# A change to a kernel

A Trainium2 kernel in raw Bass for eight cores. Each change is traced through the code before it is run; then its result is given, and at the end why.

## The inputs

From the reference program:

~~~python
D_MODEL = 2048
BATCH = 8
SEQ = 2048
DEPTH = 1
CHUNK = 64
N_MEM = 256
EPS = 1e-6
SB_HEAD_DIM = 128
SB_WIDTH = D_MODEL // 2
SB_HEADS = SB_WIDTH // SB_HEAD_DIM
SB_BLOCK = 128
SSM_INNER = D_MODEL // 2
SSM_HEAD_DIM = 64
SSM_HEADS = SSM_INNER // SSM_HEAD_DIM
SSM_GROUPS = 4
SSM_STATE = 128
SSM_CONV = 4
SSM_CHUNK = CHUNK
CONV_DIM = SSM_INNER + 2 * SSM_GROUPS * SSM_STATE
MIX_WIDTH = SB_WIDTH + SSM_INNER
IN_PROJ_DIM = 3 * SB_WIDTH + SSM_INNER + CONV_DIM + SSM_HEADS
MEM_HEADS = 4
MEM_HEAD_DIM = 128
MEM_WIDTH = MEM_HEADS * MEM_HEAD_DIM
D_FF = ((8 * D_MODEL // 3 + 127) // 128) * 128
kernel_name = "hybrid_sb_ssd_macaron_memory_layer"
def setup_inputs(seed: int = 0) -> dict:
    key = jax.random.key(seed)
    ks = iter(jax.random.split(key, 40))
    f32 = jnp.float32
    L = DEPTH
    def normal(shape, scale):
        return scale * jax.random.normal(next(ks), shape, f32)
    def gain(dim):
        return 1.0 + 0.05 * jax.random.normal(next(ks), (L, dim), f32)
    def ffn_params():
        return (gain(D_MODEL), normal((L, D_MODEL, D_FF), D_MODEL ** -0.5),
                normal((L, D_MODEL, D_FF), D_MODEL ** -0.5), normal((L, D_FF, D_MODEL), D_FF ** -0.5),
                gain(D_MODEL))
    x = normal((BATCH, SEQ, D_MODEL), 1.0)
    mem = normal((BATCH, N_MEM, D_MODEL), 1.0)
    f1 = ffn_params()
    mix_pre = gain(D_MODEL)
    w_in = normal((L, D_MODEL, IN_PROJ_DIM), D_MODEL ** -0.5)
    conv_w = normal((L, SSM_CONV, CONV_DIM), SSM_CONV ** -0.5)
    conv_b = normal((L, CONV_DIM), 0.01)
    dt0 = jnp.exp(jax.random.uniform(next(ks), (L, SSM_HEADS), f32, np.log(1e-3), np.log(1e-1)))
    dt_bias = dt0 + jnp.log(-jnp.expm1(-dt0))
    a_log = jnp.log(jax.random.uniform(next(ks), (L, SSM_HEADS), f32, 1.0, 16.0))
    d_skip = 1.0 + 0.05 * jax.random.normal(next(ks), (L, SSM_HEADS), f32)
    sb_norm = gain(SB_WIDTH)
    ssm_norm = gain(SSM_INNER)
    w_out = normal((L, MIX_WIDTH, D_MODEL), MIX_WIDTH ** -0.5)
    mix_post = gain(D_MODEL)
    mem_pre = gain(D_MODEL)
    mem_kv_norm = gain(D_MODEL)
    w_mq = normal((L, D_MODEL, MEM_WIDTH), D_MODEL ** -0.5)
    w_mkv = normal((L, D_MODEL, 2 * MEM_WIDTH), D_MODEL ** -0.5)
    w_mo = normal((L, MEM_WIDTH, D_MODEL), MEM_WIDTH ** -0.5)
    mem_post = gain(D_MODEL)
    f2 = ffn_params()
    return {"x": x, "mem": mem,
            "ffn1_pre": f1[0], "ffn1_wg": f1[1], "ffn1_wu": f1[2], "ffn1_wd": f1[3], "ffn1_post": f1[4],
            "mix_pre": mix_pre, "w_in": w_in, "conv_w": conv_w, "conv_b": conv_b, "dt_bias": dt_bias,
            "a_log": a_log, "d_skip": d_skip, "sb_norm": sb_norm, "ssm_norm": ssm_norm, "w_out": w_out,
            "mix_post": mix_post, "mem_pre": mem_pre, "mem_kv_norm": mem_kv_norm, "w_mq": w_mq,
            "w_mkv": w_mkv, "w_mo": w_mo, "mem_post": mem_post,
            "ffn2_pre": f2[0], "ffn2_wg": f2[1], "ffn2_wu": f2[2], "ffn2_wd": f2[3], "ffn2_post": f2[4]}
~~~

## The kernel

This version passes the check below. Parts that the changes do not touch are left out, as marked.

~~~python
import numpy as np
from contextlib import ExitStack
import concourse.bass as bass
import concourse.mybir as mybir
from concourse.bass_utils import run_bass_kernel_spmd
F32 = mybir.dt.float32
BF16 = mybir.dt.bfloat16
AF = mybir.ActivationFunctionType
ALU = mybir.AluOpType
AX = mybir.AxisListType
S = 2048
D = 2048
# ... lines 13 to 50 left out
    def mark(self, *key):
        self.n += self.step
        if self.sem is None:
            assert key not in self.count, (self.name, key)
            self.count[key] = self.n
        assert self.count[key] == self.n, (self.name, key)
        return self.sem, self.step
    def at(self, *key):
        return (self.sem, 1) if self.sem is None else (self.sem, self.count[key])
class Counting:
    def then_inc(self, sem, n):
        return self
class Eng:
    def __init__(self, e):
        self.e, self.seen = e, {}
    def wait_ge(self, sem, value):
        if self.e is not None and self.seen.get(id(sem), 0) < value:
            self.e.wait_ge(sem, value)
            self.seen[id(sem)] = value
    def wait_all(self, pairs):
        for sem, value in pairs:
            self.wait_ge(sem, value)
    def matmul(self, out, lhsT, rhs, start, stop, open_group=False):
        if self.e is None:
            return Counting()
        if open_group:
            return self.e.matmul(out, lhsT=lhsT, rhs=rhs, start=start, stop=stop, skip_group_check=True)
        return self.e.matmul(out, lhsT=lhsT, rhs=rhs, start=start, stop=stop)
    def transpose(self, out, in_, ident):
        return Counting() if self.e is None else self.e.transpose(out, in_, ident)
    def activation(self, out, in_, func, **kw):
        return Counting() if self.e is None else self.e.activation(out=out, in_=in_, func=func, **kw)
    def copy(self, out, in_):
        return Counting() if self.e is None else self.e.copy(out=out, in_=in_)
    def mul(self, out, in_, mul):
        return Counting() if self.e is None else self.e.mul(out=out, in_=in_, mul=mul)
    def tensor_copy(self, out, in_):
        return Counting() if self.e is None else self.e.tensor_copy(out=out, in_=in_)
    def tensor_tensor(self, out, in0, in1, op):
        return Counting() if self.e is None else self.e.tensor_tensor(out=out, in0=in0, in1=in1, op=op)
    def tensor_scalar(self, out, in0, s1, op0):
        if self.e is None:
            return Counting()
        return self.e.tensor_scalar(out=out, in0=in0, scalar1=s1, scalar2=None, op0=op0)
    def stt(self, out, in0, scalar, in1, op0, op1):
        if self.e is None:
            return Counting()
        return self.e.scalar_tensor_tensor(out=out, in0=in0, scalar=scalar, in1=in1, op0=op0, op1=op1)
# ... lines 99 to 101 left out
        return Counting() if self.e is None else self.e.reciprocal(out=out, in_=in_)
    def reduce_max(self, out, in_):
        return Counting() if self.e is None else self.e.reduce_max(out=out, in_=in_, axis=AX.X)
    def dma_start(self, out, in_):
        return Counting() if self.e is None else self.e.dma_start(out=out, in_=in_)
# ... lines 107 to 109 left out
    def add(self, g):
        self.q.append(g)
        return g
# ... lines 113 to 120 left out
        while any(x is g for x in self.q):
# ... lines 122 to 132 left out
class K:
# ... lines 134 to 152 left out
        self.P, self.A = self.sig("pe_done", 1), self.sig("act_done", 1)
        self.V, self.G = self.sig("dve_done", 1), self.sig("pool_done", 1)
    def sig(self, name, step=16):
        if name not in self.sigs:
            self.sigs[name] = Sig(name, step)
        return self.sigs[name]
# ... lines 159 to 168 left out
        self.ones_b = self.cb[:, 384:512]
# ... lines 170 to 172 left out
        self.nw = sb("nw", [128, 128], F32)
# ... lines 174 to 178 left out
        self.stg = [sb("stg%d" % i, [128, TT], F32) for i in range(4)]
        self.sq = [sb("sq%d" % i, [128, TT], BF16) for i in range(3)]
        self.rstd = sb("rstd", [128, TT], F32)
        self.rstd2 = sb("rstd2", [128, TT], F32)
        self.sg = [sb("sg%d" % i, [128, 512], F32) for i in range(3)]
        self.BIG = sb("BIG", [128, NFC * TT], BF16)
        self.psall = st.enter_context(nc.psum_tensor("ps", [128, 4096], F32))
        self.ps = [self.psall[:, i * 512:(i + 1) * 512] for i in range(8)]
# ... lines 187 to 212 left out
    def L(self, s):
        return self.sig("ld_stg%d" % s)
# ... lines 215 to 242 left out
    def act_start(self, e):
        w = self.w
        st2 = self.rstd[:, 128:256]
# ... lines 246 to 280 left out
        self.bank = {b: [] for b in range(8)}
# ... lines 282 to 309 left out
        self.bank[7] = [self.V.at("pw2")]
# ... lines 311 to 324 left out
                e.tensor_copy(out=self.nw[:], in_=self.ps[7][:, 0:128]).then_inc(*self.V.mark("nw"))
# ... lines 326 to 416 left out
    def sp_pre(self, e, tag, hi, h, la=2):
        for dc in range(la):
# ... lines 419 to 421 left out
        for dc in range(16):
# ... lines 423 to 434 left out
    def dve_pre(self, e, tag, wi, dst, ready, la=2):
        if la > 2:
            yield
        for dc in range(16):
# ... lines 439 to 443 left out
    def idle(self, n):
        for _ in range(n):
            yield
# ... lines 447 to 449 left out
        for t2 in range(2):
# ... lines 451 to 457 left out
    def act_rstd(self, e, tag, rbuf, src, pb, name, free):
        e.wait_all(free)
        for t2 in range(2):
            e.wait_ge(*self.P.at(src, tag, 15, t2))
            e.activation(out=rbuf[:, t2 * 512:(t2 + 1) * 512], in_=self.ps[pb + t2], func=AF.Ln, bias=EPS, scale=1.0 / D
                         ).then_inc(*self.A.mark(name + "ln", tag, t2))
        e.wait_ge(*self.A.at(name + "ln", tag, 1))
        e.activation(out=rbuf[:], in_=rbuf[:], func=AF.Exp, scale=-0.5).then_inc(*self.A.mark(name, tag))
    def sp_post(self, e, tag, hin, hout, h, final=False):
        for dc in range(-1, 16):
            if dc + 1 < 16:
                n = dc + 1
                s1 = (2 * n) % 4
# ... lines 471 to 481 left out
            s1 = (2 * dc) % 4
# ... lines 483 to 498 left out
    def dve_post(self, e, tag, wi, final=False):
        for dc in range(16):
            s1 = (2 * dc) % 4
            e.wait_ge(*self.L(s1).at("y", tag, dc))
            e.wait_ge(*self.A.at("r", tag))
            e.wait_ge(*self.A.at("nwh", 7))
            e.stt(out=self.stg[s1][:], in0=self.stg[s1][:], scalar=self.nw[:, wi * 16 + dc:wi * 16 + dc + 1], in1=self.rstd[:],
                  op0=ALU.mult, op1=ALU.mult).then_inc(*self.V.mark("pn", tag, dc))
            e.wait_ge(*self.V.at("pn", tag, dc))
            e.wait_ge(*self.L(s1 + 1).at("r", tag, dc))
            e.tensor_tensor(out=self.stg[s1][:], in0=self.stg[s1][:], in1=self.stg[s1 + 1][:], op=ALU.add
                            ).then_inc(*self.V.mark("res", tag, dc))
            if final:
                e.wait_ge(*self.P.at("otr", tag, dc, 0))
                e.tensor_copy(out=self.stg[s1 + 1][:, 0:512], in_=self.ps[6]).then_inc(*self.V.mark("fo", tag, dc))
# ... lines 514 to 516 left out
    def act_post(self, e, tag, lag, final=False, free=(), r2free=()):
        for dc in range(16):
            s1 = (2 * dc) % 4
            e.wait_ge(*self.V.at("res", tag, dc))
            if final:
                e.wait_ge(*self.P.at("otr", tag, dc, 1))
                e.copy(out=self.stg[s1 + 1][:, 512:1024], in_=self.ps[7]).then_inc(*self.A.mark("fo", tag, dc))
# ... lines 524 to 528 left out
    def act_rq(self, e, tag, dc, lag, src, free):
        if dc == 0:
            e.wait_all(free)
        back = 3 if lag == 2 else 1
        if dc >= back:
            e.wait_ge(*self.P.at("rst", tag, dc - back, 1))
        e.activation(out=self.ring(dc, lag), in_=src, func=AF.Square).then_inc(*self.A.mark("rq", tag, dc))
    def pe_post(self, e, tag, lag, final=False):
        for dc in range(16):
            if final:
                s1 = (2 * dc) % 4
                for q4 in range(2):
                    e.wait_all(self.bank[6 + q4])
                    e.wait_ge(*self.V.at("res", tag, dc))
                    for j in range(4):
                        jj = q4 * 4 + j
                        ins = e.transpose(self.ps[6 + q4][:, j * 128:(j + 1) * 128], self.stg[s1][:, jj * 128:(jj + 1) * 128],
                                          self.ident_f)
                    ins.then_inc(*self.P.mark("otr", tag, dc, q4))
                    self.bank[6 + q4] = [(self.A if q4 else self.V).at("fo", tag, dc)]
            elif dc >= lag:
                self.pe_rstat(e, tag, dc - lag, lag)
            yield
        if not final:
            for dc in range(16 - lag, 16):
                self.pe_rstat(e, tag, dc, lag)
    def pe_rstat(self, e, tag, dc, lag):
        for t2 in range(2):
            if dc == 0:
                e.wait_all(self.bank[6 + t2])
            e.wait_ge(*self.A.at("rq", tag, dc))
            e.matmul(self.ps[6 + t2], self.ones_b, self.ring(dc, lag)[:, t2 * 512:(t2 + 1) * 512], dc == 0, dc == 15
                     ).then_inc(*self.P.mark("rst", tag, dc, t2))
            if dc == 15:
                self.bank[6 + t2] = [self.A.at("r2ln", tag, t2)]
    def pool_ffn(self, e, n, h, base, before):
# ... lines 565 to 575 left out
        for dp in range(8):
            b = (base + 90 + 6 * dp) % 12
# ... lines 578 to 584 stand in the diff
            bg.finish(pre)
        for g, fc0, nf in groups():
            b = (base + 6 * g) % 12
# ... lines 588 to 594 stand in the diff
                        if fc == 0:
                            e.wait_ge(*xready(kc))
# ... lines 597 to 603 left out
                        if kc + 8 * pb in places:
# ... lines 605 to 608 left out
        bg.step(self.rate(n, h, 42))
        if host is not None:
            bg.finish(host)
        yield
        for dc in range(16):
# ... lines 614 to 638 left out
    def act_ffn(self, e, bg, n, h, pre, last_post, sgfree, sqfree, rfree, host=None):
# ... lines 640 to 642 left out
        for fc in range(NFC):
# ... lines 644 to 655 left out
        for dc in range(16):
# ... lines 657 to 666 left out
    def act_evac(self, e, tag, dc, src, sqfree):
        k = self.sgi(dc, 0)
        e.wait_ge(*self.P.at(*src, 0))
        if dc * 2 >= 3:
            j = dc * 2 - 3
            e.wait_ge(*self.sig("st_sg%d" % k).at(tag, j // 2, j % 2))
            e.wait_ge(*self.A.at("sq", tag, j // 2, j % 2))
        else:
            e.wait_ge(*self.V.at("ht", tag[1], tag[2], 42, 1))
        e.copy(out=self.sg[k][:], in_=self.ps[(dc % 2) * 2]).then_inc(*self.A.mark("ev", tag, dc))
        q = self.sq[dc % 2]
        for t2 in range(2):
# ... lines 679 to 685 left out
    def dve_ffn(self, e, bg, n, h, pre, last_post, htfree, host=None):
# ... lines 687 to 689 left out
        for fc in range(NFC):
# ... lines 691 to 701 left out
        for dc in range(16):
# ... lines 703 to 719 left out
    def sp_ffn(self, e, bg, n, h, pre, last_post, host=None):
# ... lines 721 to 723 left out
        for fc in range(NFC):
# ... lines 725 to 733 left out
        for dc in range(16):
# ... lines 735 to 788 left out
        for ti in range(2):
# ... lines 790 to 807 left out
    def pe_tok(self, e, name, ti, ct, tb, W, n, free, tick=None):
# ... lines 809 to 818 left out
        self.bank[b] = [free]
    def pe_inproj1(self, e, bg, preA, add_preB):
        n, i = 0, 0
        for ti in range(2):
# ... lines 823 to 890 left out
        for ti in range(2):
# ... lines 892 to 931 left out
        ti, ch = divmod(u, 16)
# ... lines 933 to 950 left out
        e.copy(out=self.evv[u % 2], in_=self.ps[b]).then_inc(*self.A.mark("v", ti, ct, tb))
    def dve_inproj1(self, e, bg, preA, add_preB):
        for ti in range(2):
# ... lines 954 to 1000 left out
        for ti in range(2):
# ... lines 1002 to 1047 left out
    PLAN = [("v", 0, 1), ("v", 1, 1)] + [("qk", g, ti) for ti in range(2) for g in range(4)]
# ... lines 1049 to 1097 left out
    def in2_before(self, i):
# ... lines 1099 to 1102 left out
        kind, g, ti = self.PLAN[i - 2]
        return [self.P.at("v", 1, g, 7) if kind == "v" else self.P.at("qk", ti, g * 4 + 3, 1)]
    def pool_in2(self, e, i):
        if i < len(self.PLAN):
            kind, g, ti = self.PLAN[i]
# ... lines 1108 to 1135 left out
        for i, (kind, g, ti) in enumerate(self.PLAN):
# ... lines 1137 to 1142 left out
    def pe_inproj2(self, e):
# ... lines 1144 to 1146 left out
        for i, (kind, g, ti) in enumerate(self.PLAN):
# ... lines 1148 to 1156 left out
            for j in range(4):
                ch = g * 4 + j
                b0 = (ch % 2) * 2
                for kc in range(16):
                    for t2 in range(2):
# ... lines 1162 to 1165 left out
                        if kc == 15:
                            ins.then_inc(*self.P.mark("qk", ti, ch, t2))
# ... lines 1168 to 1174 left out
    def act_inproj2(self, e):
# ... lines 1176 to 1178 left out
        e.wait_ge(*self.P.at("rst", ("f", 1, 1), 15, 1))
        for i, (kind, g, ti) in enumerate(self.PLAN):
            for x in range(8 if kind == "v" else 4):
# ... lines 1182 to 1185 left out
                else:
                    ch, u = g * 4 + x, ti * 16 + g * 4 + x
                    if u >= 3:
                        e.wait_ge(*self.sig("st_qk%d" % (u % 3)).at(u - 3))
                    for t2 in range(2):
                        e.wait_ge(*self.P.at("qk", ti, ch, t2))
                        e.copy(out=self.ev2[u % 3][:, t2 * 512:(t2 + 1) * 512], in_=self.ps[(ch % 2) * 2 + t2]
                               ).then_inc(*self.A.mark("qk", ti, ch, t2))
# ... lines 1194 to 1196 left out
    def dve_inproj2(self, e):
# ... lines 1198 to 1200 left out
        e.wait_ge(*self.P.at("rst", ("f", 1, 1), 15, 1))
        e.wait_ge(*self.sig("ld_sel").at(2))
        e.tensor_scalar(out=self.nsel[0:48, :], in0=self.sel[0:48, :], s1=-1.0, op0=ALU.mult).then_inc(*self.V.mark("nsel"))
        for i, (kind, g, ti) in enumerate(self.PLAN):
            for x in range(8 if kind == "v" else 4):
                for _ in range(16 if kind == "v" else 32):
# ... lines 1207 to 1209 left out
    def sp_inproj2(self, e):
        self.part1_gone(e)
        e.wait_ge(*self.V.at("res", ("f", 1, 1), 15))
        e.dma_start(out=self.rstd[:], in_=self.w["ssm_norm"].to_broadcast([128, 1024])).then_inc(*self.sig("ld_ssmw").mark(0))
        for s in range(4):
            e.wait_all(self.slot[s])
        self.sp_ssd_load(e, 0)
        self.sp_ssd_load(e, 1)
# ... lines 1218 to 1223 stand in the diff
                if kind == "v":
                    self.sp_v(e, 1, g, x)
                else:
# ... lines 1227 to 1229 left out
                    e.wait_ge(*self.A.at("qk", ti, ch, 1))
                    e.dma_start(out=dst[r0:r0 + 128, ti * TT:(ti + 1) * TT], in_=self.ev2[u % 3]
                                ).then_inc(*self.sig("st_qk%d" % (u % 3)).mark(u))
# ... lines 1233 to 1261 left out
        P, A, V, G = self.P, self.A, self.V, self.G
# ... lines 1263 to 1344 left out
        P, A, V, G = self.P, self.A, self.V, self.G
# ... lines 1346 to 1379 left out
        P, A, V, G = self.P, self.A, self.V, self.G
# ... lines 1381 to 1475 left out
    def pool_ssd(self, e):
        P, A, V, G = self.P, self.A, self.V, self.G
        h64, g3 = self.h64, self.g3
        for what, a in self.ssd_order():
# ... lines 1480 to 1491 left out
            elif what == "D2":
# ... lines 1493 to 1500 left out
                e.tensor_tensor(out=g3(self.Mh[i]), in0=g3(self.dec[i]), in1=cb3, op=ALU.mult).then_inc(*G.mark("Mh", a))
            elif what == "fin0":
# ... lines 1503 to 1510 left out
                else:
                    e.wait_ge(*self.sig("st_sg0").at(("f", 1, 1), *self.last_sg(0)))
                    e.wait_ge(*P.at("rst", ("f", 1, 1), 15, 1))
                e.tensor_tensor(out=h64(self.sg[0][:]), in0=h64(self.xtk[s][:, hs]),
                                in1=self.bc16[:, 32 + hb * 8:40 + hb * 8].rearrange("p (h o) -> p h o", o=1).to_broadcast([128, 8, 64]),
                                op=ALU.mult).then_inc(*G.mark("xs", c, hb))
                if 0 < c < 15:
                    e.wait_ge(*V.at("prevb", c - 1, hb))
                    e.tensor_tensor(out=h64(self.prevT[:, hs]), in0=h64(self.prevT[:, hs]), in1=self.bcol(self.cdec, c, hb * 8, 8, 64),
                                    op=ALU.mult).then_inc(*G.mark("pd", c, hb))
            elif what == "fin2":
# ... lines 1522 to 1527 left out
                e.tensor_tensor(out=Y, in0=Y, in1=self.szc[s][:, hs], op=ALU.mult).then_inc(*G.mark("Ym", c, hb))
    def last_sg(self, k):
        return max((dc, t2) for dc in range(16) for t2 in range(2) if self.sgi(dc, t2) == k)
# ... lines 1531 to 1545 left out
        self.qt0, self.kt0 = [xt(0), xt(1)], [xt(2), xt(3)]
        self.vt0 = self.XT[:, 4:6, :].rearrange("p c t -> p (c t)").rearrange("p (c d) -> p c d", d=256)
# ... lines 1548 to 1558 left out
    def sb_tiles(self, p):
        hp, tt, sb = self.steps[p]
        return (self.qt0, self.kt0, self.vt0) if p < 12 else (self.qth[hp % 2], self.kth, self.vh)
# ... lines 1562 to 1571 left out
    def sp_q(self, e, h, hp, qt):
        for x in range(2):
            r0 = (hp * 2 + x) * 128
            e.dma_start(out=qt[x], in_=self.sc["qT"][r0:r0 + 128, h * TT:(h + 1) * TT]
                        ).then_inc(*self.sig(self.q_sig(h, hp, x)).mark(h, hp))
    def sp_kv(self, e, hp, c, n, dst, name, kt, vt):
        for x in range(2):
            r0 = (hp * 2 + x) * 128
            e.dma_start(out=kt[x][:, dst * 128:(dst + n) * 128], in_=self.sc["kT"][r0:r0 + 128, c * 128:(c + n) * 128]
                        ).then_inc(*self.sig("ld_k%d%s" % (x, name)).mark(hp))
# ... lines 1582 to 1596 stand in the diff
            self.sp_q(e, 0, 1, self.qth[1])
            self.sp_kv(e, 1, 0, 8, 0, "A1", self.kth, self.vh)
            self.sp_q(e, 0, 2, self.qth[0])
            self.sp_kv(e, 2, 0, 8, 8, "A2", self.kth, self.vh)
            return
        hp, tt, sb = self.steps[p - 1]
        kv = lambda q, g: self.sp_kv(e, q, 4 * g, 4, 4 * g, "B%d" % g, self.kth, self.vh)
        if (tt, sb) == (0, 0) and hp:
            e.wait_ge(*self.P.at("av", p - 1))
            if hp == 1:
                self.sp_q(e, 0, 3, self.qth[1])
                self.sp_kv(e, 3, 0, 8, 0, "A3", self.kth, self.vh)
            else:
                self.sp_q(e, 1, hp - 2, self.qth[hp % 2])
                for g in ((3, 2) if hp == 2 else (1, 0)):
                    kv(0, g)
        if tt >= 2 and hp < 3 and (tt, sb) in ((3, 12), (2, 8), (2, 4), (2, 0)):
            e.wait_ge(*self.P.at("av", p - 1))
            if tt == 2 and sb == 0 and hp < 2:
                self.sp_q(e, 1, hp + 2, self.qth[hp % 2])
            kv(hp + 1, sb // 4)
    def ssd_gone(self, e):
        e.wait_ge(*self.P.at("yT", 15))
# ... lines 1620 to 1625 stand in the diff
        else:
            e.wait_ge(*self.P.at("mq", 0, 3, 1))
# ... lines 1628 to 1784 left out
    def dve_ob(self, e, p):
# ... lines 1786 to 1794 left out
        for x in range(2):
            u = 2 * o + x
            e.wait_ge(*(self.V.at("sa", u - 1) if u % 16 else self.V.at("sa0", u // 16)))
            e.tensor_tensor(out=self.osq, in0=self.ob[:, x, :], in1=self.ob[:, x, :], op=ALU.mult).then_inc(*self.V.mark("os", u))
# ... lines 1799 to 1812 left out
    def yst_free(self, e, tag, dc, t2):
        ring = 4 if tag == ("m", 1) else 3
        g = dc * 2 + t2 - ring
        if g >= 0:
            e.wait_ge(*self.yst_at(tag, g // 2, g % 2))
            e.wait_ge(*self.A.at("sq", tag, g // 2, g % 2))
# ... lines 1819 to 1829 left out
    def act_raw(self, e, tag, g):
        dc, t2 = divmod(g, 2)
        e.wait_ge(*self.V.at("ev", tag, dc, t2))
        if dc >= 2:
            e.wait_ge(*self.V.at("sta", tag, dc - 2, t2))
        elif g == 0:
            if tag[0] == "o":
                e.wait_ge(*self.P.at("rsum", tag[1], 1))
            else:
                e.wait_ge(*self.P.at("st", ("o", tag[1]), 15, 1))
            if tag == ("m", 1):
                e.wait_ge(*self.P.at("mpT", 1, 7))
        e.activation(out=self.sq[dc % 2][:, t2 * 512:(t2 + 1) * 512], in_=self.yst(tag, dc, t2)[0], func=AF.Square
                     ).then_inc(*self.A.mark("sq", tag, dc, t2))
    def dve_raw(self, e, tag, src, g, bank):
        dc, t2 = divmod(g, 2)
        e.wait_ge(*self.P.at(*src, dc, t2))
        self.yst_free(e, tag, dc, t2)
        e.tensor_copy(out=self.yst(tag, dc, t2)[0], in_=self.ps[bank]).then_inc(*self.V.mark("ev", tag, dc, t2))
    def dve_sta(self, e, tag, g):
        dc, t2 = divmod(g, 2)
        acc = self.stat(tag)[:, t2 * 512:(t2 + 1) * 512]
        s = self.sq[dc % 2][:, t2 * 512:(t2 + 1) * 512]
        e.wait_ge(*self.A.at("sq", tag, dc, t2))
        if dc == 0:
            if tag == ("m", 1):
                e.wait_ge(*self.V.at("qm", 1, 3, 1))
            elif self.before(tag):
                e.wait_ge(*self.A.at("stb", self.before(tag)))
            e.tensor_copy(out=acc, in_=s).then_inc(*self.V.mark("sta", tag, dc, t2))
        else:
            e.wait_ge(*self.V.at("sta", tag, dc - 1, t2))
            e.tensor_tensor(out=acc, in0=acc, in1=s, op=ALU.add).then_inc(*self.V.mark("sta", tag, dc, t2))
    def sp_raw(self, e, tag, g):
        dc, t2 = divmod(g, 2)
        h = tag[1]
        buf, name = self.yst(tag, dc, t2)
# ... lines 1867 to 1900 stand in the diff
        e.copy(out=self.sq[0][:], in_=self.stat(tag)).then_inc(*self.A.mark("stb", tag))
        yield
        yield
        self.act_rstd(e, tag, self.rstd, "st", b, "r", free)
        yield
    def pe_sum(self, e, tag, b):
        yield
        e.wait_ge(*self.A.at("stb", tag))
        for t2 in range(2):
            e.wait_all(self.bank[b + t2])
            e.matmul(self.ps[b + t2], self.ones_b, self.sq[0][:, t2 * 512:(t2 + 1) * 512], True, True).then_inc(*self.P.mark("st", tag, 15, t2))
# ... lines 1912 to 1916 left out
    def pe_wout(self, e, h):
        tag, banks, b = ("o", h), self.obanks(h), 4 if h else 6
        yield
        e.wait_ge(*self.A.at("ssb", h))
        for t2 in range(2):
            e.wait_all(self.bank[b + t2])
            e.matmul(self.ps[b + t2], self.ones_b, self.sq[0][:, t2 * 512:(t2 + 1) * 512], True, True).then_inc(*self.P.mark("rsum", h, t2))
            self.bank[b + t2] = [self.A.at("rsln", h, t2)]
        yield
        yield from self.idle(10)
        for dc in range(16):
# ... lines 1928 to 1931 left out
            for t2 in range(2):
                bk = banks[(dc * 2 + t2) % len(banks)]
                e.wait_all(self.bank[bk])
                for k, fc in enumerate(list(range(8, 16)) + list(range(8))):
                    if dc == 0 and t2 == 0:
                        e.wait_ge(*(self.sig("ld_mixs%d" % (fc - 8)).at(h) if fc >= 8 else self.V.at("wp", h, fc)))
# ... lines 1938 to 1940 left out
                    if k % 4 == 3:
# ... lines 1942 to 1949 stand in the diff
        e.wait_ge(*self.V.at("sa", 15 + 16 * h))
        if h:
            e.wait_ge(*self.P.at("st", ("m", 0), 15, 1))
        e.copy(out=self.sq[0][:], in_=self.ssacc).then_inc(*self.A.mark("ssb", h))
# ... lines 1954 to 1957 left out
        for t2 in range(2):
            e.wait_ge(*self.P.at("rsum", h, t2))
            e.activation(out=self.rstd2[:, t2 * 512:(t2 + 1) * 512], in_=self.ps[b + t2], func=AF.Ln, bias=EPS, scale=1.0 / 1024
                         ).then_inc(*self.A.mark("rsln", h, t2))
        e.wait_ge(*self.A.at("rsln", h, 1))
        e.activation(out=self.rstd2[:], in_=self.rstd2[:], func=AF.Exp, scale=-0.5).then_inc(*self.A.mark("rsb", h))
        yield from self.idle(10)
        yield from self.act_raws(e, tag, 4)
        yield from self.act_sum(e, tag, b, [self.V.at("pn", ("m", 0), 15)] if h else [self.V.at("yn", 15)])
    def dve_wout(self, e, h):
# ... lines 1968 to 1973 left out
        for k in range(8):
            e.wait_ge(*self.L(k % 4).at("wp", h, k))
# ... lines 1976 to 1980 left out
            e.stt(out=self.XT[:, k, :], in0=self.stg[k % 4][:], scalar=self.pw2[:, k:k + 1], in1=self.rstd2[:], op0=ALU.mult, op1=ALU.mult
                  ).then_inc(*self.V.mark("wp", h, k))
# ... lines 1983 to 2001 left out
    def sp_wp(self, e, h, k):
        s = k % 4
        e.wait_all(self.slot[s])
        e.dma_start(out=self.stg[s][:], in_=self.sc["oT_raw"][k * 128:(k + 1) * 128, h * TT:(h + 1) * TT]).then_inc(*self.L(s).mark("wp", h, k))
# ... lines 2006 to 2008 left out
    def pe_memory(self, e, h):
        P, A, V = self.P, self.A, self.V
# ... lines 2011 to 2013 left out
        for m in range(4):
            for t2 in range(2):
                e.wait_all(self.bank[b0 + t2])
                for kc in range(16):
                    if m == 0 and t2 == 0:
                        e.wait_ge(*V.at("xw", ("o", h), kc))
# ... lines 2020 to 2027 left out
        for k in range(9):
# ... lines 2029 to 2057 left out
            if k < 8:
# ... lines 2059 to 2061 left out
                for j in range(8):
                    ins = e.transpose(pTb[:, j * 128:(j + 1) * 128], self.pn[h][k % 2][:, j * 128:(j + 1) * 128], self.ident_b)
# ... lines 2064 to 2067 left out
        for dc in range(16):
            for t2 in range(2):
# ... lines 2070 to 2072 left out
                    ins = e.matmul(self.ps[b0 + t2], self.Wo[h][:, m, dc * 128:(dc + 1) * 128], self.omT3[h][:, m, t2 * 512:(t2 + 1) * 512],
                                   m == 0, m == 3)
# ... lines 2075 to 2082 stand in the diff
        b0, h4, s = self.hbank(h), self.h4, self.s4
        yield from self.idle(33)
        sc4 = h4(self.psall[:, b0 * 512:b0 * 512 + 1024])
        for k in range(9):
            if k:
# ... lines 2088 to 2090 left out
                e.copy(out=self.pT[h], in_=self.ps[b0].bitcast(BF16)).then_inc(*A.mark("mpT", h, k - 1))
# ... lines 2092 to 2108 left out
        yield from self.act_sum(e, ("m", h), b0, [self.V.at("pn", ("o", h), 15)])
    def dve_memory(self, e, h):
        P, A, V = self.P, self.A, self.V
        b0, h4, s = self.hbank(h), self.h4, self.s4
        for g in range(9):
            if g:
                m, t2 = divmod(g - 1, 2)
                e.wait_ge(*P.at("mq", h, m, t2))
                e.wait_ge(*A.at("r2", ("o", h)))
                e.tensor_tensor(out=self.qTm3[h][:, m, t2 * 512:(t2 + 1) * 512], in0=self.ps[b0 + t2],
                                in1=self.rstd2[:, t2 * 512:(t2 + 1) * 512], op=ALU.mult).then_inc(*V.mark("qm", h, m, t2))
            yield from self.idle(4 if g < 8 else 1)
        sc4 = h4(self.psall[:, b0 * 512:b0 * 512 + 1024])
        for k in range(9):
            yield
            yield
            if k < 8:
# ... lines 2126 to 2130 left out
                e.tensor_scalar(out=s[:, 4:8], in0=s[:, 0:4], s1=-(128.0 ** -0.5), op0=ALU.mult).then_inc(*V.mark("mmx", h, k))
# ... lines 2132 to 2152 left out
    def sp_memory(self, e, h):
# ... lines 2154 to 2158 left out
        yield from self.idle(3)
    def blk(self, tag, dc):
        if tag == ("o", 0):
            b = 4 + dc % 4
            return self.Wa[:, b * 2048:(b + 1) * 2048].bitcast(F32)
        c = 5 + 2 * (dc % 4) if tag == ("o", 1) else 2 * dc if dc < 12 else 27 + 2 * (dc - 12)
        return self.BIG[:, c * TT:(c + 2) * TT].bitcast(F32)
    def sp_post2_load(self, e, tag, hin, n):
        h, s = tag[1], n % 4
        cols = slice(h * TT, (h + 1) * TT)
        e.wait_all(self.slot[s])
        for t2 in range(2):
            e.wait_ge(*self.yst_at(tag, n, t2))
        e.dma_start(out=self.stg[s][:], in_=self.yraw[n * 128:(n + 1) * 128, cols]).then_inc(*self.L(s).mark("y", tag, n))
        self.slot[s] = [self.V.at("res", tag, n)]
        if tag == ("m", 0):
            if n == 0:
                e.wait_ge(*self.P.at("av", len(self.steps) - 1))
                e.wait_ge(*self.A.at("ssb", 1))
                for x in range(2):
                    e.wait_ge(*self.sig("st_ob%d" % x).at(15))
        elif n >= 4:
            e.wait_ge(*self.sig("st_b%d" % s).at(2, n - 4, h))
            e.wait_ge(*self.A.at("rq", tag, n - 4))
            e.wait_ge(*self.V.at("xw", tag, n - 4))
        elif h:
            e.wait_ge(*self.V.at("pre", "f2A", 15))
            e.wait_ge(*self.h_at(3, 2 + n, 0))
            e.wait_ge(*self.h_at(3, 3 + n, 0))
        else:
            e.wait_ge(*self.P.at("o", 0, 15, 1))
# ... lines 2190 to 2229 stand in the diff
            e.wait_ge(*self.V.at("res", src, dc))
            e.stt(out=dst[:, dc, :], in0=self.blk(src, dc), scalar=self.nw[:, wi * 16 + dc:wi * 16 + dc + 1],
                  in1=self.rstd2[:], op0=ALU.mult, op1=ALU.mult).then_inc(*self.V.mark("pre", tag, dc))
            yield
    def paced(self, gen, n):
        for _ in gen:
            yield from self.idle(n)
# ... lines 2237 to 2248 stand in the diff
            yield from self.dve_wout(e, 0)
        yield from self.paced(self.dve_post2(e, ("o", h), 3, self.mx(h), 4), 1)
        yield from self.dve_memory(e, h)
    def sp_host(self, e, h):
        if h == 0:
            yield from self.sp_wout(e, 0)
# ... lines 2255 to 2265 stand in the diff
        bg.add(self.dve_post2(e, ("m", 0), 5))
        for k, _ in enumerate(self.dve_wout(e, 1)):
            self.wout2_step(bg, k)
    def sp_wout2(self, e, bg):
        bg.add(self.sp_post2(e, ("m", 0), 2, 3))
# ... lines 2271 to 2279 stand in the diff
        tile = lambda i, after: self.pool_w(e, ("o", i), self.wtile(i), 4, wo[:, (i % 4) * 512:(i % 4 + 1) * 512], 512, after)
        left = lambda i: [self.P.at("o", i // 4, (i % 4) * 4 + 3, 1)]
        for i in range(2):
            tile(i, [self.P.at("qk", 1, 11 + 4 * i, 1)])
# ... lines 2284 to 2297 left out
    def pool_mq1(self, e):
        e.wait_ge(*self.V.at("pre", "f2A", 15))
        for dc in range(16):
# ... lines 2301 to 2305 left out
    def lay_mem(self):
# ... lines 2307 to 2318 left out
        self.pn = [[wb(6, 1)[:, i * 1024:(i + 1) * 1024] for i in range(2)], [self.sq[i][:] for i in range(2)]]
# ... lines 2320 to 2325 left out
    def sp_memkv(self, e):
        for mb in range(2):
            for half in range(2):
                cs = slice(half * 1024, (half + 1) * 1024)
                e.wait_all(self.slot[half])
                e.dma_start(out=self.stg[half][:], in_=self.mem[mb * 128:(mb + 1) * 128, cs]).then_inc(*self.L(half).mark("m", mb))
                e.wait_all(self.slot[2 + half])
# ... lines 2333 to 2338 stand in the diff
            yield
        yield from self.idle(4 + 12 + 2 + 1)
# ... lines 2341 to 2346 stand in the diff
                e.wait_ge(*self.L(half).at("m", mb))
                if mb or half:
                    e.wait_ge(*A.at("msq", mb - 1 + half, 1 - half))
                else:
                    e.wait_ge(*P.at("rst", ("f", 1, 0), 15, 1))
                e.activation(out=self.sq[2][:], in_=self.stg[half][:], func=AF.Square, accum_out=ss[:, half:half + 1]).then_inc(*A.mark("msq", mb, half))
# ... lines 2353 to 2359 left out
            e.copy(out=self.mT3[:, 8:16, mb * 128:(mb + 1) * 128], in_=self.ps[7].bitcast(BF16).rearrange("p (c m) -> p c m", m=128)).then_inc(*A.mark("mT", mb))
            yield
        for h in range(4):
            if h % 2:
                e.wait_ge(*P.at("km", h))
                e.copy(out=self.kTm[:, h * 256:(h + 1) * 256], in_=self.ps[7][:, 0:256]).then_inc(*A.mark("km", h))
            yield
        yield from self.idle(12)
        yield
        e.wait_ge(*P.at("vm", 1))
        e.copy(out=self.vm[:, 512:1024], in_=self.ps[7]).then_inc(*A.mark("vm", 1))
        yield
        yield
# ... lines 2373 to 2378 stand in the diff
            e.tensor_tensor(out=ss[:, 2:3], in0=ss[:, 0:1], in1=ss[:, 1:2], op=ALU.add).then_inc(*V.mark("mss", mb))
            e.wait_ge(*A.at("mrs", mb))
            for half in range(2):
                e.wait_ge(*self.L(half).at("m", mb))
                e.wait_ge(*self.L(2 + half).at("m", mb))
# ... lines 2384 to 2386 left out
                e.stt(out=self.mnb[:, half * 1024:(half + 1) * 1024], in0=self.stg[half][:], scalar=ss[:, 3:4], in1=self.stg[2 + half][:],
                      op0=ALU.mult, op1=ALU.mult).then_inc(*V.mark("mnb", mb, half))
# ... lines 2389 to 2398 left out
        yield from self.idle(12)
# ... lines 2400 to 2402 left out
        yield
# ... lines 2404 to 2409 stand in the diff
            for q8 in range(2):
# ... lines 2411 to 2432 left out
        yield from self.idle(12)
        e.wait_ge(*self.w_at(8, "kv", 1))
        for mb in range(2):
# ... lines 2436 to 2459 left out
        fc = (n - 4) * 2
# ... lines 2461 to 2475 left out
    def act_fin(self, e, dc):
# ... lines 2477 to 2480 left out
        e.copy(out=pl[0], in_=self.ps[(dc % 2) * 2]).then_inc(*self.A.mark("ev", tag, dc))
        for t2 in range(2):
            e.wait_ge(*(self.V if t2 else self.A).at("ev", tag, dc))
            e.wait_ge(*self.P.at("st", tag if dc >= 2 else ("f", 2, 0), dc - 2 if dc >= 2 else dc + 14, t2))
            e.activation(out=self.sq[dc % 2][:, t2 * 512:(t2 + 1) * 512], in_=pl[t2], func=AF.Square).then_inc(*self.A.mark("sq", tag, dc, t2))
# ... lines 2486 to 2510 left out
        for dc in range(16):
# ... lines 2512 to 2522 left out
        for dc in range(16):
# ... lines 2524 to 2533 left out
        for dc in range(16):
# ... lines 2535 to 2543 left out
        P = self.P
# ... lines 2545 to 2557 left out
        bg = Bg()
        self.pe_start(e)
        bg.add(self.pe_phase0(e))
        pre = None
# ... lines 2562 to 2572 left out
        pre = bg.add(self.idle(16))
# ... lines 2574 to 2582 left out
        P, A, V = self.P, self.A, self.V
        bg = Bg()
# ... lines 2585 to 2587 left out
        pre = None
# ... lines 2589 to 2599 left out
        pre = bg.add(self.idle(16))
# ... lines 2601 to 2609 left out
        P, A, V = self.P, self.A, self.V
        bg = Bg()
# ... lines 2612 to 2614 left out
        pre = None
# ... lines 2616 to 2626 left out
        pre = bg.add(self.dve_pre2(e, "f2A", 6, ("m", 0), self.XT, [A.at("r2", ("m", 0)), P.at("o", 1, 15, 1)]))
# ... lines 2628 to 2636 left out
        P, A, V = self.P, self.A, self.V
# ... lines 2638 to 2647 left out
        bg = Bg()
        self.sp_start(e)
        bg.add(self.sp_phase0(e))
        pre = None
# ... lines 2652 to 2662 left out
        pre = bg.add(self.idle(16))
# ... lines 2664 to 2714 left out
def kernel(**inputs):
    inputs = {k: np.asarray(v) for k, v in inputs.items()}
    res = run(inputs)
    return np.stack([r["out"] for r in res.results], axis=0).astype(np.float32)
~~~

## The check

Each version is built for the chip and then run in the instruction-level simulator with its race detector on. The run must end, and the outputs must be finite and agree with the reference within bounds. A version can fail by a data race, a semaphore race, a deadlock, NaN or inf, wrong values, a read of memory that it has not written, or a refusal by the build. The simulator fills memory that was never written with NaN and refuses most reads of bytes that still belong to an earlier tile.

## Change 1, to the kernel above

~~~diff
--- before.py
+++ after.py
@@ -578,7 +578,7 @@
             after = [self.P.at("up", n, h, (40, 42)[dp], 1)] if dp < 2 else [self.P.at("down", n, h, 2 * dp - 3, 1)]
             self.pool_w(e, ("d", n, h, dp), b, 6, wd[:, dp * 256:(dp + 1) * 256], 256, after)
     def rate(self, n, h, fc):
-        return 6 if (n, h) == (2, 0) and fc < 27 else 1
+        return 7 if (n, h) == (2, 0) and fc < 24 else 1
     def pe_ffn(self, e, bg, n, h, base, xready, pre, last_post, host=None):
         tag = ("f", n, h)
         if pre is not None:
@@ -588,7 +588,7 @@
             tiles = ((self.wview(b, 3, nf * 128, 16), 0, "gate", "g", b), (self.wview(b + 3, 3, nf * 128, 16), 2, "up", "u", b + 3))
             for j in range(nf):
                 fc = fc0 + j
-                places = () if fc == 0 else (15,) if self.rate(n, h, fc - 1) == 1 else (5, 10, 15, 21, 26, 31)
+                places = () if fc == 0 else (15,) if self.rate(n, h, fc - 1) == 1 else (4, 9, 13, 18, 22, 27, 31)
                 for W, pb, name, wk, wb in tiles:
                     e.wait_ge(*self.w_at(wb, wk, n, h, g))
                     for kc in range(16):
@@ -1218,6 +1218,8 @@
         steps = self.sp_ssd(e)
         tick = self.ticker(steps)
         for i, (kind, g, ti) in enumerate(self.PLAN):
+            if (kind, g, ti) == ("qk", 1, 1):
+                self.sp_sb_first(e)
             for x in range(8 if kind == "v" else 4):
                 for _ in range(15 if kind == "v" else 31):
                     tick()
@@ -1582,15 +1584,16 @@
         e.dma_start(out=vt[:, dst:dst + n, :],
                     in_=self.sc["v_tok"][c * 128:(c + n) * 128, hp * 256:(hp + 1) * 256].rearrange("(c p) d -> p c d", p=128)
                     ).then_inc(*self.sig("ld_v" + name).mark(hp))
+    def sp_sb_first(self, e):
+        e.wait_ge(*self.P.at("qk", 0, 15, 1))
+        for u in (13, 14, 15):
+            e.wait_ge(*self.sig("st_qk%d" % (u % 3)).at(u))
+        for k in range(2):
+            e.wait_ge(*self.sig("st_evv%d" % k).at(30 + k))
+        self.sp_q(e, 0, 0, self.qt0)
+        self.sp_kv(e, 0, 0, 8, 0, "A0", self.kt0, self.vt0)
     def sp_sb_loads(self, e, p):
         if p == 0:
-            e.wait_ge(*self.P.at("qk", 0, 15, 1))
-            for u in (9, 10, 11, 12, 13, 14, 15):
-                e.wait_ge(*self.sig("st_qk%d" % (u % 3)).at(u))
-            for k in range(2):
-                e.wait_ge(*self.sig("st_evv%d" % k).at(30 + k))
-            self.sp_q(e, 0, 0, self.qt0)
-            self.sp_kv(e, 0, 0, 8, 0, "A0", self.kt0, self.vt0)
             e.wait_ge(*self.P.at("qk", 1, 15, 1))
             for u in (29, 30, 31):
                 e.wait_ge(*self.sig("st_qk%d" % (u % 3)).at(u))
@@ -1620,6 +1623,8 @@
         e.wait_ge(*self.V.at("mix", 15))
         e.wait_ge(*self.G.at("Ym", 15, 1))
         e.wait_ge(*self.A.at("ss1c", 15))
+        for u in (29, 30, 31):
+            e.wait_ge(*self.sig("st_qk%d" % (u % 3)).at(u))
     def sp_mixs(self, e, h):
         if h == 0:
             e.wait_ge(*self.P.at("qk", 0, 15, 1))
@@ -1867,34 +1872,29 @@
         e.wait_ge(*self.V.at("ev", tag, dc, t2))
         e.dma_start(out=self.yraw[dc * 128:(dc + 1) * 128, h * TT + t2 * 512:h * TT + (t2 + 1) * 512], in_=buf
                     ).then_inc(*self.sig(name).mark(tag, dc, t2))
+    def raw_slots(self, per):
+        return 32 * per + 5
     def act_raws(self, e, tag, per):
-        for g in range(32):
-            if g:
-                self.act_raw(e, tag, g - 1)
-            yield from self.idle(per)
-        self.act_raw(e, tag, 31)
-        yield
-        yield
+        for k in range(self.raw_slots(per)):
+            g, r = divmod(k - per - (2 if per > 2 else 1), per)
+            if r == 0 and 0 <= g < 32:
+                self.act_raw(e, tag, g)
+            yield
     def dve_raws(self, e, tag, src, per, banks):
-        for g in range(32):
-            if g:
-                self.dve_raw(e, tag, src, g - 1, banks[(g - 1) % len(banks)])
-            if g > 1:
-                self.dve_sta(e, tag, g - 2)
-            yield from self.idle(per)
-        self.dve_raw(e, tag, src, 31, banks[31 % len(banks)])
-        self.dve_sta(e, tag, 30)
-        yield
-        self.dve_sta(e, tag, 31)
-        yield
+        for k in range(self.raw_slots(per)):
+            g, r = divmod(k - per, per)
+            if r == 0 and 0 <= g < 32:
+                self.dve_raw(e, tag, src, g, banks[g % len(banks)])
+            g, r = divmod(k - (2 * per if per > 2 else 3), per)
+            if r == 0 and 0 <= g < 32:
+                self.dve_sta(e, tag, g)
+            yield
     def sp_raws(self, e, tag, per):
-        for g in range(32):
-            if g:
-                self.sp_raw(e, tag, g - 1)
-            yield from self.idle(per)
-        self.sp_raw(e, tag, 31)
-        yield
-        yield
+        for k in range(self.raw_slots(per)):
+            g, r = divmod(k - per, per)
+            if r == 0 and 0 <= g < 32:
+                self.sp_raw(e, tag, g)
+            yield
     def act_sum(self, e, tag, b, free):
         for t2 in range(2):
             e.wait_ge(*self.V.at("sta", tag, 15, t2))
@@ -1942,8 +1942,7 @@
                         if k == 15:
                             self.bank[bk] = [self.V.at("ev", tag, dc, t2)]
                         yield
-        yield
-        yield
+        yield from self.idle(5)
         yield from self.pe_sum(e, tag, b)
     def act_wout(self, e, h):
         tag, b = ("o", h), 4 if h else 6
@@ -2075,8 +2074,7 @@
                 ins.then_inc(*P.mark("mw", h, dc, t2))
                 self.bank[b0 + t2] = [V.at("ev", tag, dc, t2)]
                 yield
-        yield
-        yield
+        yield from self.idle(5)
         yield from self.pe_sum(e, tag, b0)
     def act_memory(self, e, h):
         P, A, V = self.P, self.A, self.V
@@ -2190,40 +2188,72 @@
         e.wait_ge(*self.h_at(hin, n, h))
         e.dma_start(out=self.blk(tag, n), in_=self.hT[hin][n * 128:(n + 1) * 128, cols]).then_inc(*self.sig("ld_b%d" % s).mark(tag, n))
     def sp_post2(self, e, tag, hin, hout):
-        h = tag[1]
-        for dc in range(-3, 16):
-            if dc + 3 < 16:
-                self.sp_post2_load(e, tag, hin, dc + 3)
-            if dc >= 0:
+        h, la = tag[1], 4 if tag == ("m", 0) else 2
+        for n in range(la):
+            self.sp_post2_load(e, tag, hin, n)
+        yield
+        for dc in range(18):
+            if dc + la < 16:
+                self.sp_post2_load(e, tag, hin, dc + la)
+            if dc < 16:
                 e.wait_ge(*self.V.at("res", tag, dc))
                 e.dma_start(out=self.hT[hout][dc * 128:(dc + 1) * 128, h * TT:(h + 1) * TT], in_=self.blk(tag, dc)
                             ).then_inc(*self.sig("st_b%d" % (dc % 4)).mark(hout, dc, h))
-                yield
+            yield
+        yield from self.idle(2)
     def dve_post2(self, e, tag, wi, xw=None, wn=0):
+        yield
         if tag == ("o", 1):
             for dc in range(12, 16):
                 e.wait_ge(*self.h_at(3, dc, 0))
-        for dc in range(16):
-            s, b = dc % 4, self.blk(tag, dc)
-            e.wait_ge(*self.L(s).at("y", tag, dc))
-            e.wait_ge(*self.A.at("r", tag))
-            e.stt(out=self.stg[s][:], in0=self.stg[s][:], scalar=self.nw[:, wi * 16 + dc:wi * 16 + dc + 1], in1=self.rstd[:],
-                  op0=ALU.mult, op1=ALU.mult).then_inc(*self.V.mark("pn", tag, dc))
-            e.wait_ge(*self.V.at("pn", tag, dc))
-            e.wait_ge(*self.sig("ld_b%d" % s).at(tag, dc))
-            e.tensor_tensor(out=b, in0=self.stg[s][:], in1=b, op=ALU.add).then_inc(*self.V.mark("res", tag, dc))
-            if xw is not None:
-                e.wait_ge(*self.V.at("res", tag, dc))
-                e.wait_ge(*self.P.at("o", tag[1], 15, 1))
-                e.tensor_scalar(out=xw[:, dc, :], in0=b, s1=self.nw[:, wn * 16 + dc:wn * 16 + dc + 1], op0=ALU.mult
-                                ).then_inc(*self.V.mark("xw", tag, dc))
-            yield
-    def act_post2(self, e, tag, r2free):
-        for dc in range(16):
-            e.wait_ge(*self.V.at("res", tag, dc))
-            self.act_rq(e, tag, dc, 1, self.blk(tag, dc), ())
-            yield
-        self.act_rstd(e, tag, self.rstd2, "rst", 6, "r2", r2free)
+        for dc in range(18):
+            if dc >= 2:
+                e.wait_ge(*self.A.at("rq", tag, dc - 2))
+                if dc == 2:
+                    e.tensor_copy(out=self.rstd2[:], in_=self.sq[2][:]).then_inc(*self.V.mark("st2", tag, 0))
+                else:
+                    e.wait_ge(*self.V.at("st2", tag, dc - 3))
+                    e.tensor_tensor(out=self.rstd2[:], in0=self.rstd2[:], in1=self.sq[2][:], op=ALU.add).then_inc(*self.V.mark("st2", tag, dc - 2))
+            if dc < 16:
+                s, b = dc % 4, self.blk(tag, dc)
+                e.wait_ge(*self.L(s).at("y", tag, dc))
+                e.wait_ge(*self.A.at("r", tag))
+                e.stt(out=self.stg[s][:], in0=self.stg[s][:], scalar=self.nw[:, wi * 16 + dc:wi * 16 + dc + 1], in1=self.rstd[:],
+                      op0=ALU.mult, op1=ALU.mult).then_inc(*self.V.mark("pn", tag, dc))
+                e.wait_ge(*self.V.at("pn", tag, dc))
+                e.wait_ge(*self.sig("ld_b%d" % s).at(tag, dc))
+                e.tensor_tensor(out=b, in0=self.stg[s][:], in1=b, op=ALU.add).then_inc(*self.V.mark("res", tag, dc))
+                if xw is not None:
+                    e.wait_ge(*self.V.at("res", tag, dc))
+                    e.wait_ge(*self.P.at("o", tag[1], 15, 1))
+                    e.tensor_scalar(out=xw[:, dc, :], in0=b, s1=self.nw[:, wn * 16 + dc:wn * 16 + dc + 1], op0=ALU.mult
+                                    ).then_inc(*self.V.mark("xw", tag, dc))
+            yield
+        yield from self.idle(2)
+    def act_post2(self, e, tag):
+        yield
+        for dc in range(18):
+            if 1 <= dc < 17:
+                e.wait_ge(*self.V.at("res", tag, dc - 1))
+                if dc > 1:
+                    e.wait_ge(*self.V.at("st2", tag, dc - 2))
+                e.activation(out=self.sq[2][:], in_=self.blk(tag, dc - 1), func=AF.Square).then_inc(*self.A.mark("rq", tag, dc - 1))
+            if dc == 17:
+                e.wait_ge(*self.V.at("st2", tag, 15))
+                e.copy(out=self.sq[2][:], in_=self.rstd2[:]).then_inc(*self.A.mark("st2b", tag))
+            yield
+        yield
+        self.act_rstd(e, tag, self.rstd2, "rst", 6, "r2", [])
+        yield
+    def pe_post2(self, e, tag):
+        yield from self.idle(19)
+        e.wait_ge(*self.A.at("st2b", tag))
+        for t2 in range(2):
+            e.wait_all(self.bank[6 + t2])
+            e.matmul(self.ps[6 + t2], self.ones_b, self.sq[2][:, t2 * 512:(t2 + 1) * 512], True, True).then_inc(*self.P.mark("rst", tag, 15, t2))
+            self.bank[6 + t2] = [self.A.at("r2ln", tag, t2)]
+        yield
+        yield
     def dve_pre2(self, e, tag, wi, src, dst, ready):
         for dc in range(16):
             e.wait_all(ready)
@@ -2237,12 +2267,12 @@
     def pe_host(self, e, h):
         if h == 0:
             yield from self.pe_wout(e, 0)
-        yield from self.paced(self.pe_post(e, ("o", h), 1), 1)
+        yield from self.paced(self.pe_post2(e, ("o", h)), 1)
         yield from self.pe_memory(e, h)
     def act_host(self, e, h):
         if h == 0:
             yield from self.act_wout(e, 0)
-        yield from self.paced(self.act_post2(e, ("o", h), [self.V.at("pre", "f2A", 15) if h else self.V.at("wp", 0, 7)]), 1)
+        yield from self.paced(self.act_post2(e, ("o", h)), 1)
         yield from self.act_memory(e, h)
     def dve_host(self, e, h):
         if h == 0:
@@ -2255,11 +2285,11 @@
         yield from self.paced(self.sp_post2(e, ("o", h), 1, 2), 1)
         yield from self.sp_memory(e, h)
     def pe_wout2(self, e, bg):
-        bg.add(self.pe_post(e, ("m", 0), 1))
+        bg.add(self.pe_post2(e, ("m", 0)))
         for k, _ in enumerate(self.pe_wout(e, 1)):
             self.wout2_step(bg, k)
     def act_wout2(self, e, bg):
-        bg.add(self.act_post2(e, ("m", 0), [self.V.at("wp", 1, 7)]))
+        bg.add(self.act_post2(e, ("m", 0)))
         for k, _ in enumerate(self.act_wout(e, 1)):
             self.wout2_step(bg, k)
     def dve_wout2(self, e, bg):
@@ -2271,9 +2301,9 @@
         for k, _ in enumerate(self.sp_wout(e, 1)):
             self.wout2_step(bg, k)
     def wout2_step(self, bg, k):
-        if k >= 13 and k % 7 == 0:
+        if k >= 12 and k % 6 == 0:
             bg.step(1)
-        if k == 136:
+        if k == 138:
             bg.drain()
     def pool_wout(self, e):
         wo, kv = self.w["w_out"], self.w["w_mkv"]
@@ -2333,6 +2363,7 @@
                 e.dma_start(out=self.stg[2 + half][:], in_=self.w["mem_kv_norm"][:, cs].to_broadcast([128, 1024])).then_inc(*self.L(2 + half).mark("m", mb))
                 self.slot[half] = [self.V.at("mnb", mb, half), self.A.at("msq", mb, half)]
                 self.slot[2 + half] = [self.V.at("mnb", mb, half)]
+            yield from self.idle(0 if mb else 5)
             yield
             yield
             yield
@@ -2341,6 +2372,7 @@
     def act_memkv(self, e):
         P, A, V = self.P, self.A, self.V
         ss = self.bc16[:, 48:52]
+        yield from self.idle(5)
         for mb in range(2):
             yield
             for half in range(2):
@@ -2373,6 +2405,7 @@
     def dve_memkv(self, e):
         P, A, V = self.P, self.A, self.V
         ss = self.bc16[:, 48:52]
+        yield from self.idle(5)
         for mb in range(2):
             yield
             e.wait_ge(*A.at("msq", mb, 1))
@@ -2404,6 +2437,7 @@
         yield
     def pe_memkv(self, e):
         P, A, V = self.P, self.A, self.V
+        yield from self.idle(5)
         for mb in range(2):
             yield
             yield
~~~

### Trace

1. Hunks in order.
- `rate`: 7 steps for fc<24 (was 6, fc<27), FFN (2,0) only.
- `places`: seven tick positions.
- `sp_inproj2`: calls `sp_sb_first` before PLAN entry ("qk",1,1).
- `sp_sb_first`: the A0 loads into `qt0/kt0/vt0` (XT rows 0..5), moved out of `p == 0`, with waits on u 13,14,15.
- `ssd_gone`: waits for st_qk 29..31.
- `act_raws/dve_raws/sp_raws`: slot formula over 32*per+5 slots. PE tails become idle(5).
- `sp_post2`: lookahead 4 for ("m",0), otherwise 2.
- `dve_post2/act_post2/pe_post2`: squares in `sq[2]`, fp32 sum in `rstd2`, bf16 copy back to `sq[2]`, one matmul pair in banks 6,7.
- Hosts and wout2 use these, stepping every 6th k, with drain at 138.
- memkv: 5 idle slots on SP, ACT, DVE and PE.

2. Rate. Others step 7 after each of fc 0..23, while PE spreads the steps of fc-1 over fc. Is the list the right length? `kc + 8 * pb` gives 0..15 for pb 0 and 16..31 for pb 2. (4,9,13) and (18,22,27,31) make seven. At fc=24 `rate(23)` is 7, and at fc=25 `rate(24)` is 1, giving (15,). Counts agree.

3. Early A0 loads. Which sources must be complete? The q rows 0..255 and k rows of hp 0, cols 0..1023, come from units u<16. Before ("qk",1,1), SP has issued u=0..19. Semaphores st_qk1, st_qk2 and st_qk0 carry 13, 14 and 15 as their last ti=0 units, and earlier units of each residue have lower counts. Could the wait for u=13 be met by store 16 instead? ACT waits `st_qk(u-3)` before it overwrites `ev2`, and SP issues store 16 only after `A.at("qk",1,0,1)`, so store 13 landed first. The same holds for 17 over 14, 18 over 15, and 19 over 16. The counts are unambiguous, and dropping 9..12 loses nothing. v_tok is covered by st_evv 30 and 31, whose units precede the qk part of PLAN.

4. Are the destination bytes free? PE reads of the first half end with `P.at("qk",0,15,1)`, still waited. PLAN puts both v groups and all ti=0 groups earlier. Might SSD use XT at that point? SSD loads 0 and 1 are issued at the start of `sp_inproj2`, while XT is still needed. The layout of later SSD buffers is left out; the old waits before this load were likewise only those moved. No printed line names an SSD access to XT. SP blocks on nothing new: it has already waited for A of u=19, beyond PE's qk 0.

5. `ssd_gone` asks for stores 29..31. They follow `A.at("qk",ti,ch,1)` on SP and need no attention instruction, so no cycle arises. They are the final values on their semaphores. The callers are left out.

6. Raws with per=4: DVE evacuates g at k=4g+4, ACT squares at 4g+6, DVE accumulates at 4g+8. First: 4, 6, 8. Middle g=15: 64, 66, 68. Last g=31: 128, 130, 132, inside 133 slots. With per=1: g+1, g+2, g+3, last 32, 33, 34, inside 37. Negative k gives negative g and is filtered.

7. Does any order turn on itself for per=1? DVE at slot k runs raw(k-1), then sta(k-3). raw(g) needs sq(g-3), at ACT slot g-1, and the store of g-3 from SP slot g-2. sq(g) needs ev(g) and sta(g-4), DVE slot g-1. PE g needs its bank's ev(g-2), DVE slot g-1. Every edge goes to an equal or earlier slot, with same-slot edges only from DVE to SP. For per=4 the distances are larger. PE's tail is 128+5 or 32+5, so the sums start together.

8. `sp_post2` with la=4: iteration dc loads dc+4 before storing dc. Does the load wait for that very store? The branch `elif n >= 4: ... st_b ... n - 4` would do so, but ("m",0) takes `if tag == ("m", 0)` first, and its sixteen `blk` regions are distinct: c=0,2..22 and 27,29,31,33. The stg slot wait is `V.at("res", tag, dc)`, which needs only loads already issued. For la=2, load dc+2 waits for store, rq and xw of dc-2. The store was issued two iterations back; rq(dc-2) is ACT iteration dc-1. At dc=13 the last load is 15, waiting on 11. It closes for both depths.

9. Post2 handshake. DVE dc=0 makes res 0; ACT dc=1 makes rq 0; DVE dc=2 waits rq 0 and copies `sq[2]` to `rstd2` (st2 0). ACT dc=2 waits res 1 and st2 0 before overwriting `sq[2]`. Middle: ACT dc=9 writes rq 8 after st2 7, which DVE dc=9 makes from rq 7 of ACT dc=8. Last: DVE dc=17 makes st2 15 from rq 15 of ACT dc=16; ACT dc=17 waits st2 15 and copies `rstd2` to `sq[2]`. Each read-after-write on DVE waits `st2(dc-3)`. Element 0 overwrites by copy, so no old value enters; all 16 are added. Rounding is bf16 squares, fp32 sum, bf16 copy: small.

10. Slots: after ACT's initial yield, dc=17 is slot 18; PE's idle(19) puts the matmuls in slot 19; ACT's extra yield puts Ln in slot 20. The matmuls wait st2b, and Ln waits `P.at("rst",tag,15,t2)`, which is marked. Ln overwriting `rstd2` is therefore ordered behind the ACT copy read. Banks 6,7 go through `self.bank`; start and stop are both True, so each is a whole group.

11. `rstd2` is now written much earlier, and the r2free waits are gone. Can it hit a live value? Its earlier readers include `wp`, `qm` and `pre f2A` on DVE; what orders the write behind them? For ("m",0) in wout(1), DVE post2 step 0 is at k=12 and its first `rstd2` write at k=30; PE's first wout output, slots 12 to 15, already needs wp, and DVE's first raw, slot 16, waits for that output. For ("o",1), SP's first block load waits `V.at("pre","f2A",15)`, and res 0 waits that load, so the write follows pre. The lines placing wp in `dve_wout` are left out. A Trainium skill section, "Two Vector instructions with no wait between them", concerns differing SBUF quadrants; these operands all span 128 partitions from 0, so it does not arise.

12. Could `stat(tag)` be `rstd2`? Its body is left out; the wait on `qm 1 3 1` suggests so for ("m",1) only, and memory(1) starts after post2 of ("o",1). The other tags chain through stb and coexisted with the old r2 write.

13. `sq[2]` before rq 0: for ("o",0) the last writes are the `msq` Squares of `act_memkv`, and ACT waits for DVE's `mss`, which waits for them; later tags follow ACT's own r2ln wait on PE. act_raw touches only `sq[0]` and `sq[1]`.

14. Stepping: k=12,18,...,138 is 22 steps. Each post2 generator yields 21 times: SP 1+18+2, DVE 1+18+2, ACT 1+18+1+1, PE 19+2. The 22nd ends it. wout lasts beyond 145. `act_sum` for ("o",1) writes `rstd` after slot 145, behind `V.at("pn",("m",0),15)` at k=108.

15. memkv: SP loads mb 0 at slot 0 and mb 1 at slot 9; ACT, DVE and PE start mb 0 at 5 and mb 1 at 9. The mb 1 loads wait mnb(0), DVE work of slots 5 to 7. Aligned, and every slot reuse keeps its wait.

16. Weighing: no fault found. The riskiest new access is the running sum in `rstd2`, closed at its start by the waits of step 11 and at its end by `e.wait_ge(*self.V.at("st2", tag, 15))`; next is the early XT load, closed by `P.at("qk", 0, 15, 1)`. Remaining doubt sits in left-out layouts and host lengths. The forecast is a pass.

Verdict before the run: it passes the check (chance of passing: 83 in 100).

### Result

The version passed the check. It also gave the right result on a Trainium2 chip.

## Why change 1 passed

A near version failed with a data race:

~~~text
RaceCondition: Single-core race (core 0)
WRITE(BIG) without proper synchronization with prior op READ(BIG) that updates st_qk0 to 176, but this WRITE only waited on st_qk0 >= 160. The prior op is SDMA packets on HWDGE queue of SP (qSPDynamicHW) engines 0,1,2,3,4,5,6,7,8,9,10,11,12,13,14,15 (#515 on engine 0).
Prior Instruction I-38968 :  SP DMACopy out=[dt.bfloat16@kT_set+1573888:[[2048, 128], [1, 1024]]] in=[dt.bfloat16@BIG_set+17408:[[44032, 128], [1, 1024]]] queue=qSPDynamicHW mode=Copy oob_is_err=True cce_op=AluOpType.bypass single_packet=False ant_dge_precooked=True  update:S[st_qk0]+=16
[cut]
~~~

From that version to this one:

~~~diff
--- before.py
+++ after.py
@@ -1624,4 +1624,6 @@
         e.wait_ge(*self.G.at("Ym", 15, 1))
         e.wait_ge(*self.A.at("ss1c", 15))
+        for u in (29, 30, 31):
+            e.wait_ge(*self.sig("st_qk%d" % (u % 3)).at(u))
     def sp_mixs(self, e, h):
         if h == 0:
~~~

The riskiest place is the `ev2` space in BIG once `sp_sb_first` is issued ahead of the last stores. The near version's message names a store to kT at offset 1573888 = 768 × 2048 + 1024: k row 768 is channel 14, second half, so u = 30. It is the eleventh unit on `st_qk0` (0, 3, … 30), hence 176. The racing write had seen only 160, u = 27, the value that `ACT` waits for with `u - 3`.

The two versions differ only in the `ssd_gone` loop. `(u % 3)` for 29, 30, 31 names all three semaphores at their last counts, so whatever calls it cannot overwrite BIG while SDMA still reads those stores. The writer is cut off; likely it is an attention-stage write behind `ssd_gone`.

In the kernel before the change, the A0 loads stood in `p == 0`, after every store on the same SP queue. Likely their completion covered store 30: the Trainium skill's DMA page says that a semaphore increment is a strongly ordered write, landing after that engine's earlier writes. Moved before ("qk",1,1), they precede stores 20 to 31 and cover none of them. The deciding rule is that a compute engine rewrites the source of a store on SP's queue only after a wait for that store's full count or for a later completion on the same queue that covers it, and the message enforces it.

The trace in hindsight. The forecast was right, but the deciding risk was only brushed. Step 5 tested the new waits for a cycle and for final counts, both correctly, and never asked what the moved loads had ordered before. Step 4 is false in "the old waits before this load were likewise only those moved": seven `st_qk` units, 9 to 15, were waited and three were kept, and the load's old place after all the stores went too. Step 16 ranks `rstd2` and the XT load as riskiest and omits BIG. Steps 4, 5, 11, 12 and 16 lean on left-out layouts, callers or bodies. The pass settles those doubts for the simulator, and the chip gave the right result.

To carry over. When DMA loads move ahead of stores on one queue, list the buffers whose reuse was guarded only through those loads' completion, and check that each store's full count is now waited for before its source is rewritten.
